# A change to a kernel

A Trainium2 kernel in Tile. Each change is traced through the code before it is run; then its result is given, and at the end why.

## The inputs

From the reference program:

~~~python
D_MODEL = 1024
BATCH = 1
SEQ = 512
DEPTH = 1
HEAD_DIM = 64
FOX_HEADS = 8
NSA_HEADS = 8
NSA_KV_HEADS = 2
CMP_BLOCK = 32
CMP_STRIDE = 16
CMP_HIDDEN = 256
SLC_BLOCK = 64
SLC_TOPK = 16
WINDOW = 512
Q_BLOCK = 128
N_GROUPS = 4
EXPERTS_PER_GROUP = 4
N_EXPERTS = N_GROUPS * EXPERTS_PER_GROUP
TOP_K_IN_GROUP = 2
D_EXPERT = 512
RMS_EPS = 1e-6
NEG_INF = -1e30
FORCE_SCORE = 1e4
FOX_W = FOX_HEADS * HEAD_DIM
NSA_W = NSA_HEADS * HEAD_DIM
NSA_KV_W = NSA_KV_HEADS * HEAD_DIM
IN_COLS = (FOX_W, FOX_W, FOX_W, FOX_HEADS,
           NSA_W, NSA_KV_W, NSA_KV_W, NSA_KV_W, NSA_KV_W, NSA_KV_W, NSA_KV_W, 3 * NSA_HEADS,
           D_MODEL, D_MODEL)
D_IN = sum(IN_COLS)
A_HEADS = 8
A_HEAD_DIM = 64
A_WIDTH = A_HEADS * A_HEAD_DIM
DECAY_LORA = 64
ICLR_LORA = 64
DECAY_SCALE = 0.6065306597
GN_EPS = 64e-5
B_HEADS = 8
QK_NOPE_DIM = 64
QK_ROPE_DIM = 32
V_HEAD_DIM = 64
Q_LORA_RANK = 256
KV_LORA_RANK = 128
B_WIDTH = B_HEADS * V_HEAD_DIM
ROPE_THETA = 10000.0
NORM_EPS = 1e-6
def setup_inputs(seed=0):
    out = dict(first_inputs(seed))
    for name, value in second_inputs(seed + 1).items():
        if name != "x":
            out[name + "_2"] = value
    return out
def setup_inputs(seed=0):
    import zlib
    import numpy as np
    out = dict(_drawn_inputs(seed))
    spreads = {}
    factors = {'fox_q_g': 6.794,
     'fox_k_g': 3.632,
     'nsa_q_g': 7.496,
     'nsa_k_g': 5.155,
     'b_router': 8.0,
     'b_gate_2': 23.002,
     'k_k_2': 47.704,
     'gn_bias_2': 57.281,
     'g_q_2': 8.0,
     'g_kv_2': 6.847,
     'w0_2': 3.307,
     'w_decay_up_2': 5.807,
     'w_iclr_up_2': 2.775,
     'k_a_2': 8.0,
     'gn_gain_2': 8.0}
    for name, (base, spread) in spreads.items():
        noise = np.random.default_rng([zlib.crc32(name.encode()), seed]).standard_normal(out[name].shape)
        drawn = base * np.exp(spread * noise) if base else spread * noise
        out[name] = __import__('jax').numpy.asarray(drawn.astype(out[name].dtype))
    for name, factor in factors.items():
        out[name] = (out[name] * factor).astype(out[name].dtype)
    return out
~~~

## The kernel

This version passes the check below. Parts that the changes do not touch are left out, as marked.

~~~python
import math
from contextlib import ExitStack
import numpy as np
import concourse.bass as bass
import concourse.tile as tile
from concourse import mybir
from concourse._compat import with_exitstack
FT = mybir.dt.float32
FR = mybir.dt.float32r
F16 = mybir.dt.float16
BF = mybir.dt.bfloat16
I32 = mybir.dt.int32
# ... lines 13 to 22 left out
NS = 96
RA = 20
RB = 9
LA, LH, CX, GE = (4,6,3,2)
YB = 2
EM = {mybir.EngineType.PE, mybir.EngineType.DVE, mybir.EngineType.Activation}
PB = 6
# ... lines 30 to 32 left out
class Ctx:
# ... lines 34 to 43 left out
        bufs = {"mm": 2, "s": 2, "pt": 2, "pv": 1, "x": 1}[tag]
# ... lines 45 to 47 left out
    def open_weights(self, es, raw, parts):
        self.wp = es.enter_context(self.tc.tile_pool(name="wp", bufs=1, reuse_waits="tile"))
        self.raw_bufs, self.part_bufs = raw, parts
# ... lines 51 to 85 left out
            wh = self.wp.tile([128, m, n], FR, name="wh", bufs=self.part_bufs)
# ... lines 87 to 95 left out
        nc.tensor.matmul(out, xh, wh, start=start, stop=False)
        nc.tensor.matmul(out, xh, wl, start=False, stop=False)
        nc.tensor.matmul(out, xl, wh, start=False, stop=stop)
# ... lines 99 to 102 left out
    def linear_steps(self, xh, xl, w, c0, n, emit, raws=()):
        K = w.shape[0]
        g = 4 if n <= 256 else 2
        ws, bank = [], {}
        def load(k0):
            ws.extend(self.weight_piece(w[k0:k0 + 128 * g, c0:c0 + n].rearrange("(k p) n -> p k n", p=128), [g, n],
                                        raws[k0 // (128 * g)] if raws else None))
        def product(i, k):
# ... lines 111 to 114 left out
            self.mm3(bank[0], h[:, ts], l[:, ts], *ws[k], k == 0, k == K // 128 - 1)
            if k == K // 128 - 1:
                emit(i, bank[0])
        return ([(max(1, g * n // 512), lambda k0=k0: load(k0)) for k0 in range(0, K, 128 * g)],
                [(3 * n / 2400, lambda i=i, k=k: product(i, k)) for i in range(NT) for k in range(K // 128)])
    def channel_steps(self, xh, xl, w, c0, n, emit):
        K = w.shape[0]
        ws, bank = [], {}
        def load(k0):
            ws.extend(self.weight_piece(w[k0:k0 + 512, c0:c0 + n].rearrange("(k p) n -> p k n", p=128), [4, n]))
        def product(a, k):
# ... lines 126 to 128 left out
            self.mm3(bank[0], *(x[:, 128 * a:128 * a + 128] for x in ws[k]), h, l, k == 0, k == K // 128 - 1)
            if k == K // 128 - 1:
                emit(c0 // 128 + a, bank[0])
        return ([(max(1, 4 * n // 512), lambda k0=k0: load(k0)) for k0 in range(0, K, 512)],
# ... lines 133 to 328 left out
        wh = self.pool.tile([128, 2, n], FR, name="q", bufs=8)
# ... lines 330 to 363 left out
        live = {}
# ... lines 365 to 461 left out
def first_mixer(c, I, at, hh, hl):
# ... lines 463 to 469 left out
        return at.tile([128, NT, 512], FT, name=name, tag=tag, bufs=1)
# ... lines 471 to 496 left out
    def load(j):
        steps[j // 2][0][j % 2][1]()
# ... lines 499 to 516 left out
    wfh = c.wp.tile([128, 8, 32], FR, name="wh", bufs=c.part_bufs)
# ... lines 518 to 523 left out
    load(0)
    halves(0, 0)
    halves(0, 1)
    load(1)
    products(0, 0, 0)
    for i in range(1, NT):
# ... lines 530 to 535 left out
        if i < 3:
            load(i + 1)
# ... lines 538 to 585 left out
        row.append(at.tile([128, S], FT, name="t", bufs=2))
# ... lines 587 to 601 left out
    def up(c0):
        m = {}
        def emit(a, ps):
            nc.vector.scalar_tensor_tensor(m[a], m[a], 1.0, ps, op0=OP.add, op1=OP.mult)
            nc.scalar.dma_start(md[128 * a:128 * a + 128], m[a])
        return {f"a{c0}": c.channel_steps(hh, hl, w_in[:, 2848:], c0, 256, lambda a, ps: m.update({a: opened(ps)})),
                f"u{c0}": c.channel_steps(lambda: ot, None, I["w_fox_up"][0], c0, 256, emit)}
# ... lines 609 to 631 left out
    for c0 in range(0, D, 256):
        jobs |= up(c0)
# ... lines 634 to 726 left out
        self.c, self.at = c, at
# ... lines 728 to 750 left out
        c, nc, at = self.c, self.c.nc, self.at
# ... lines 752 to 771 left out
        c, nc, at = self.c, self.c.nc, self.at
# ... lines 773 to 789 left out
        c, nc, at = self.c, self.c.nc, self.at
# ... lines 791 to 808 left out
        c, nc, at = self.c, self.c.nc, self.at
# ... lines 810 to 848 left out
        c, nc, at = self.c, self.c.nc, self.at
# ... lines 850 to 914 left out
def route(c, I, mh, ml, x2d, td, xp, keep):
# ... lines 916 to 939 left out
    slots = keep.tile([128, NS], BF, name="slots")
    nc.gpsimd.iota(slots, pattern=[[1, NS]], base=1, channel_multiplier=0, allow_small_or_imprecise_dtypes=True)
# ... lines 942 to 1056 left out
    def slot_map(ranks, auxs, b):
        P = []
        for i in range(NT):
            p = sm.tile([128, NS], BF, name="P", bufs=8)
            if b:
                sh = sm.tile([128, 1], FT, name="sh", bufs=4)
                nc.vector.tensor_scalar(sh, ranks(i), -float(NS * b), None, op0=OP.add)
# ... lines 1064 to 1067 left out
        def rest():
            ps = c.bank("x", [NS, 5])
            for i in range(NT):
                nc.tensor.matmul(ps, P[i], auxs(i), start=i == 0, stop=i == NT - 1)
            ix = sm.tile([NS, 1], FT, name="slx")
            nc.vector.tensor_reduce(ix, ps[:, :2], axis=AX.X, op=OP.add)
            to = sm.tile([NS, 1], I32, name="slt", bufs=8)
            nc.vector.tensor_scalar(to, ix, 4096.0, None, op0=OP.add)
            wt = sm.tile([NS, 1], FT, name="slw", bufs=8)
# ... lines 1077 to 1080 left out
def experts(c, I, td, x2d, pools, R, aux, cnt, slot_map):
    nc, tc = c.nc, c.tc
    mo, raws = pools
    def room(name="xe", **kw):
        xe = mo.tile([NS, D], FT, name=name, **kw)
# ... lines 1086 to 1091 left out
    def parts(raw):
        wh = mo.tile([128, 1024], FR, name="wh", bufs=PB)
        wl = mo.tile([128, 1024], FR, name="wl", bufs=PB)
        c.split(wh, wl, raw)
        return wh, wl
    def load(w, n, k, m=None, queue=nc.sync):
        if m is None:
            r = mo.tile([128, 1024], FT, name="rawo", tag="y", bufs=YB)
        else:
            r = (raws if m < RA else mo).tile([128, 1024], FT, name="rawe", bufs=RA if m < RA else RB)
        if n < 2:
            queue.dma_start(r.rearrange("p (a n) -> p a n", a=2),
                              w[256 * k:256 * k + 256].rearrange("(p a) n -> p a n", p=128))
        else:
            queue.dma_start(r, w[128 * k:128 * k + 128])
        return r
    def channels(xe):
        xh = mo.tile([128, 8, NS], FR, name="xh", bufs=1)
        xl = mo.tile([128, 8, NS], FR, name="xl", bufs=1)
        xk = xe.rearrange("n (k p a) -> n k a p", a=2, p=128)
        for q in range(2):
            pt = c.bank("pt", [128, 4, NS])
            for k in range(4):
                nc.tensor.transpose(pt[:, k], xk[:, 2 * q + k // 2, k % 2], c.ident[:NS, :NS])
            c.split(xh[:, 4 * q:4 * q + 4], xl[:, 4 * q:4 * q + 4], pt)
        return xh, xl
    def up(x, p, k, wh, wl):
        for a in range(2):
            ws = slice(512 * a, 512 * a + 512)
            c.mm3(p, x[0][:, 2 * k + a], x[1][:, 2 * k + a], wh[:, ws], wl[:, ws], k + a == 0, k == 3 and a == 1)
    def hidden(p):
        hid = mo.tile([NS, 512], FT, name="hid", bufs=2)
        nc.scalar.activation(hid, p[0], AF.Silu)
        nc.vector.tensor_mul(hid, hid, p[1])
        return hid
    def hidden_channels(hid):
        pt = c.bank("pv", [128, 4, NS])
        for k in range(4):
            nc.tensor.transpose(pt[:, k], hid[:, 128 * k:128 * k + 128], c.ident[:NS, :NS])
        hh = mo.tile([128, 4, NS], FR, name="hh", bufs=2)
        hl = mo.tile([128, 4, NS], FR, name="hl", bufs=2)
        c.split(hh, hl, pt)
        return hh, hl
    def down(h, p, k, wh, wl):
        for a in range(2):
            ws = slice(512 * a, 512 * a + 512)
            c.mm3(p[a], h[0][:, k], h[1][:, k], wh[:, ws], wl[:, ws], k == 0, k == 3)
    def result(p, to, wt):
        y = mo.tile([NS, D], FT, name="y", bufs=YB)
        nc.scalar.activation(y[:, :512], p[0], AF.Copy, scale=wt)
        nc.scalar.activation(y[:, 512:], p[1], AF.Copy, scale=wt)
        nc.gpsimd.indirect_dma_start(out=x2d, out_offset=bass.IndirectOffsetOnAxis(ap=to, axis=0), in_=y, in_offset=None,
                                     bounds_check=S - 1, oob_is_err=False, compute_op=OP.add)
    def banks(tag):
        return [c.bank(tag, [NS, 512]) for _ in range(2)]
    w = [I[n][0] for n in ("w_gate", "w_up", "w_down")]
    pieces = []
    for e in range(17):
        pieces += [(e, n, k) for n in range(2) for k in range(4)] if e < 16 else []
        pieces += [(e - 1, 2, k) for k in range(4)] if e else []
    loaded, split = [], []
    def fetch(n, queue=nc.sync):
        while len(loaded) < min(n, len(pieces)):
            e, m, k = pieces[len(loaded)]
            loaded.append(load(w[m][e], m, k, len(loaded) % (RA + RB), queue))
    def ahead(n):
        while len(split) < min(n, len(pieces)):
            split.append(parts(loaded[len(split)]))
            fetch(len(split) + RA + RB)
    def slot(e):
        return slot_map(lambda i: R[:, i, e:e + 1], lambda i: aux[:, i, e], 0)
    fetch(RA + 6)
    rd = c.dram.tile([16, 128, NT], FT, name="rd")
    ad = c.dram.tile([16, 128, NT * 5], BF, name="ad")
    cnti = mo.tile([128, 1], I32, name="cnti", bufs=1)
    nc.vector.tensor_copy(cnti, cnt)
    at, xe = {}, {}
    rooms = [room(f"xe{a}", bufs=1) for a in range(GE)]
    with tc.manual_schedule(engines={mybir.EngineType.Pool}):
        fetch(RA + 6, nc.gpsimd)
        for e in range(GE):
            at[e] = slot(e)[1]()
            xe[e] = gather(at[e][0], rooms[e])
            if not e:
# ... lines 1176 to 1181 stand in the diff
        nc.gpsimd.tensor_copy(re, R.rearrange("p i e -> p e i"))
        nc.gpsimd.tensor_copy(ae, aux.rearrange("p i e a -> p e i a"))
        nc.sync.dma_start(rd.rearrange("e p i -> p e i"), re)
        nc.sync.dma_start(ad.rearrange("e p a -> p e a"), ae.rearrange("p e i a -> p e (i a)"))
        with tc.For_i(0, 16, 1) as e:
            ev = bass.ds(e, 1)
            r1 = mo.tile([128, NT], FT, name="r1", bufs=1)
            a1 = mo.tile([128, NT, 5], BF, name="a1", bufs=1)
            nc.sync.dma_start(r1, rd[ev].rearrange("e p i -> (e p) i"))
            nc.sync.dma_start(a1.rearrange("p i a -> p (i a)"), ad[ev].rearrange("e p a -> (e p) a"))
            for b in range(1, -(-S // NS)):
                to, wt = slot_map(lambda i: r1[:, i:i + 1], lambda i: a1[:, i], b)[1]()
# ... lines 1194 to 1207 stand in the diff
            if (n, k) == (0, 0):
                p = banks("mm")
            if n < 2:
                up(x[0], p[n], k, *split[j])
            else:
                if k == 0:
                    pd = banks("s" if e < 15 else "mm")
                down(h[e], pd, k, *split[j])
            for m, f in late:
                if m == j:
                    f()
            if (n, k) == (0, 1) and e + GE < 16:
                P, rest = slot(e + GE)
            if (n, k) == (1, 0) and e + GE < 16:
                at[e + GE] = rest()
                xe[e + GE] = gather(at[e + GE][0], rooms[e % GE])
            if (e, n, k) == (15, 0, 2):
                ps = c.bank("x", [NS, S])
                for i in range(NT):
                    nc.tensor.matmul(ps[:, 128 * i:128 * i + 128], P[i], c.identb, start=True, stop=True)
                PT = raws.tile([NS, S], FR, name="rawe", bufs=RA)
                nc.scalar.activation(PT, ps, AF.Copy)
            if (n, k) == (1, 3):
                hid[e] = hidden(p)
                late.append((j + (LH if e < 15 else 2), lambda e=e: h.update({e: hidden_channels(hid[e])})))
                if e < 15:
                    late.append((j + (CX if e else 0), lambda e=e: x.update({0: channels(xe[e + 1])})))
                    if not e:
                        late[-1][1]()
            if (n, k) == (2, 3) and e < 15:
                result(pd, *at[e])
        yh, yl = (raws.tile([NS, D], FR, name="rawe", bufs=RA) for _ in range(2))
        for q in range(2):
            c.split(yh[:, 512 * q:512 * q + 512], yl[:, 512 * q:512 * q + 512], pd[q], at[15][1])
    def combine(i):
        for q in range(2):
            ps = c.bank("s", [128, 512])
            qs = slice(512 * q, 512 * q + 512)
            nc.tensor.matmul(ps, PT[:, 128 * i:128 * i + 128], yh[:, qs], start=True, stop=False)
            nc.tensor.matmul(ps, PT[:, 128 * i:128 * i + 128], yl[:, qs], start=False, stop=True)
            nc.vector.tensor_add(x[i][:, qs], x[i][:, qs], ps)
        nc.gpsimd.dma_start(x2d[128 * i:128 * i + 128], x[i])
    grow = raws.tile([128, D], FT, name="rawe", bufs=RA)
    nc.gpsimd.dma_start(grow, I["g_pre_2"][None, :].to_broadcast([128, D]))
    ws = [raws.tile([128, 2, 416], FT, name="rawe", bufs=RA) for _ in range(4)]
    x = [raws.tile([128, D], FT, name="rawe", bufs=RA) for _ in range(NT)]
    with tc.manual_schedule(engines={mybir.EngineType.SP}):
        for a, k in ((False, 0), (False, 1), (True, 0), (True, 1), (False, 2), (True, 2), (False, 3), (True, 3)):
            if a:
                nc.sync.dma_start(x[k], x2d[128 * k:128 * k + 128])
            else:
                nc.sync.dma_start(ws[k], I["w_in_2"][256 * k:256 * k + 256, 2176:2592].rearrange("(k p) n -> p k n", p=128))
    return x, combine, grow, raws.tile([128, D], FT, name="rawe", bufs=RA), ws
def first_block(c, I, x2d):
    nc, tc = c.nc, c.tc
    left = ExitStack()
    c.open_weights(left, 2, 9)
    c.hp = left.enter_context(tc.tile_pool(name="hp", bufs=1, reuse_waits="tile"))
    hh = c.hp.tile([128, 8, S], FR, name="hh", tag="f16", bufs=2)
    hl = c.hp.tile([128, 8, S], FR, name="hl", tag="f16", bufs=2)
    td = c.dram.tile([S, D], FT, name="td")
    with tc.manual_schedule(engines={mybir.EngineType.PE}):
        with ExitStack() as es:
            c.small(es, "sm1")
            at = es.enter_context(tc.tile_pool(name="at", bufs=1, reuse_waits="tile"))
            mh, ml = first_mixer(c, I, at, hh, hl)
        right = ExitStack()
        rw = right.enter_context(tc.tile_pool(name="rw", bufs=1, side="right", reuse_waits="tile"))
        c.small(right, "sm2", "right")
        with tc.tile_pool(name="xr", bufs=1, side="right", reuse_waits="tile") as xp:
            routed = route(c, I, mh, ml, x2d, td, xp, rw)
    left.close()
    with tc.tile_pool(name="mo", bufs=1, reuse_waits="tile") as mo:
        early = experts(c, I, td, x2d, (mo, rw), *routed)
    return early, right
KAPPA = 0.6065306597
CH = 64
NC = S // CH
def linear_T(c, uh, ul, piece, n, ps):
    for k in range(8):
        c.mm3(ps[:n], *piece[k], uh[:, k], ul[:, k], k == 0, k == 7)
class Rwkv:
    def __init__(self, c, I, rk, pr):
        self.c, self.I, self.rk, self.pr = c, I, rk, pr
# ... lines 1292 to 1309 left out
    def prepare(self, uh, ul, fill, rate):
        c, nc, I, rk, pr = self.c, self.c.nc, self.I, self.rk, self.pr
# ... lines 1312 to 1342 left out
        for p in range(4):
            ws = slice(128 * p, 128 * p + 128)
            out = []
            for (wh, wl), t, b, nm in ((ups[0], tw, "w0", "sw"), (ups[1], ta, "a0", "av")):
                ps = c.bank("s", [128, S])
                nc.tensor.matmul(ps, wh[:, ws], t, start=True, stop=False)
                nc.tensor.matmul(ps, wl[:, ws], t, start=False, stop=True)
# ... lines 1350 to 1817 left out
def second_block(c, I, x2d, early, right, out):
# ... lines 1819 to 1828 left out
    with tc.tile_pool(name="xp2", bufs=1, reuse_waits="tile") as xp, tc.manual_schedule(engines={mybir.EngineType.PE}):
        x, get, grow, scr, ws = early
        c.turned(x, get, lambda: grow, [xp.tile([128, D], FT, name="xg", bufs=2) for _ in range(2)], scr, uh, ul,
                 c.linear_steps(uh, ul, w_in, 2176, 416, lambda i, ps: nc.scalar.activation(zc[:, i], ps, AF.Copy), ws),
# ... lines 1833 to 1839 left out
    def z_a(p):
        ws, bank = [], {}
        def load(k0):
            ws.extend(c.weight_piece(w_in[512 * k0:512 * k0 + 512, 1664 + 128 * p:1792 + 128 * p].rearrange(
                "(k p) n -> p k n", p=128), [4, 128]))
        def product(k):
            if k == 0:
                bank[0] = c.bank("mm", [128, 512])
            c.mm3(bank[0], *ws[k], uh[:, k], ul[:, k], k == 0, k == 7)
# ... lines 1849 to 1852 left out
        return [(1, lambda k=k: load(k)) for k in range(2)], [(0.64, lambda k=k: product(k)) for k in range(8)]
# ... lines 1854 to 1866 left out
    with tc.tile_pool(name="rk", bufs=1, reuse_waits="tile") as rk, ExitStack() as es:
# ... lines 1868 to 1875 left out
        def load(a):
            od2[a] = c2.tile([128, 2, 512], FT, name="od2", tag="zc", bufs=1)
            nc.sync.dma_start(od2[a], od[256 * a:256 * a + 256].rearrange("(i p) n -> p i n", p=128))
# ... lines 1879 to 1886 left out
        def up(c0):
            m = {}
            def emit(a, ps):
                nc.vector.scalar_tensor_tensor(m[a], m[a], 1.0, ps, op0=OP.add, op1=OP.mult)
                nc.scalar.dma_start(md[128 * a:128 * a + 128], m[a])
            return {f"b{c0}": c.channel_steps(uh, ul, w_in[:, 4128:], c0, 256,
                                              lambda a, ps: m.update({a: opened(D // 128 + a, ps)})),
                    f"u{c0}": c.channel_steps(lambda: ot, None, I["w_out_b_2"], c0, 256, emit)}
        c.share = SHARE
        zs = rk.tile([128, 4, S], FT, name="zs", tag="sw", bufs=1)
        with tc.manual_schedule(engines={mybir.EngineType.PE}):
            load(0)
            jobs = {"z0": z_a(0), "z1": z_a(1), "t0": ([], [(1.0, lambda: turn(0)), (1.0, lambda: turn(1)), (0.0, lambda: load(1))]),
                    "z2": z_a(2), "z3": z_a(3), "t1": ([], [(1.0, lambda: turn(2)), (1.0, lambda: turn(3))])}
            for c0 in range(0, D, 256):
                jobs |= up(c0)
# ... lines 1903 to 1958 left out
~~~

## The check

Each version is built for the chip and then run in the instruction-level simulator with its race detector on. The run must end, and the outputs must be finite and agree with the reference within bounds. A version can fail by a data race, a semaphore race, a deadlock, NaN or inf, wrong values, a read of memory that it has not written, or a refusal by the build. The simulator fills memory that was never written with NaN and refuses most reads of bytes that still belong to an earlier tile. Tile gives a tile its slot at its first write; tiles of one tag take their slots in the order in which the code first writes them, while other ready work may be reordered; a deadlock over slots is found when the kernel is built.

## Change 1, to the kernel above

~~~diff
--- before.py
+++ after.py
@@ -1176,6 +1176,7 @@
                 fetch(RA + 9, nc.gpsimd)
         fetch(RA + RB, nc.gpsimd)
         most = nc.values_load(cnti[0:1, 0:1], min_val=0, max_val=S)
+    ahead(LA)
     with tc.If(most > NS):
         re = mo.tile([128, 16, NT], FT, name="re", bufs=1)
         ae = mo.tile([128, 16, NT, 5], BF, name="ae", bufs=1)
@@ -1194,14 +1195,13 @@
                 we = [v[ev].rearrange("e a b -> (e a) b") for v in w]
                 x, p, pd = channels(gather(to, room(tag="y", bufs=YB))), banks("mm"), banks("s")
                 for n in range(3):
-                    ks = [parts(load(we[n], n, k)) for k in range(4)]
                     if n == 2:
                         h = hidden_channels(hidden(p))
                     for k in range(4):
-                        up(x, p[n], k, *ks[k]) if n < 2 else down(h, pd, k, *ks[k])
+                        ws = parts(load(we[n], n, k))
+                        up(x, p[n], k, *ws) if n < 2 else down(h, pd, k, *ws)
                 result(pd, to, wt)
     with tc.manual_schedule(engines=EM):
-        ahead(PB - 1)
         x, hid, h, rest, late = {0: channels(xe[0])}, {}, {}, None, []
         for j, (e, n, k) in enumerate(pieces):
             ahead(j + LA)
~~~

### Trace

1. The hunks.
- Hunk 1 adds `ahead(LA)`, LA = 4, before `with tc.If(most > NS)`. It runs `parts` four times (tags `wh`, `wl` of pool `mo`, `bufs=PB` = 6 each), reads `rawe` tiles and calls `fetch`.
- Hunk 2 replaces the list `ks` of four `parts(load(...))` with one `ws = parts(load(we[n], n, k))` inside the k loop. It touches tags `wh`, `wl`, `y` (YB = 2) and banks `mm`, `s`, `pv`.
- Hunk 3 removes `ahead(PB - 1)` from the `manual_schedule(engines=EM)` block.

2. `ahead(4)` by hand. `loaded` holds RA + RB = 29 pieces after `fetch(RA + RB, nc.gpsimd)`. Indices 0..19 sit in `raws` (20 slots), 20..28 in `mo` (9 slots). Trip 1 does `parts(loaded[0])`, then `fetch(30)` loads piece 29 with m = 29 % 29 = 0, into `raws`. Trips 2..4 split pieces 1..3 and load pieces 30..32 with m = 1..3. Can a new load lack a slot? Piece 29 needs a slot of the full `raws` tag, which `c.split(wh, wl, raw)` of piece 0 frees. That split stands before the `If` and needs only the load of piece 0 and a free `wh`/`wl` slot. All six are free, so each of the four loads has its release in the same region.

3. Slots held across the `If`. `split[0..3]` hold 4 of 6 `wh` slots and 4 of 6 `wl` slots. Their readers are `up(x[0], p[n], k, *split[j])`, j = 0..3, after the `If`, whose block is scheduled as one unit. Two slots per tag remain inside it. The old list of four would not have fitted, which makes hunk 2 decisive. Both pool tags are shared: `parts` is the same function in both places.

4. Inner loop with two slots, b = 1..5 (`-(-512 // 96)` = 6). For n = 0, k = 0: load, split into free slot A, `up` reads it. At k = 1 slot B is taken. At k = 2 the split waits for A, released by the matmuls of k = 0. Those need `x` and A, both written earlier in the code, and the bank `p[0]`. Every release depends only on earlier code, so no cycle forms.

5. n = 2 in the new order. `h = hidden_channels(hidden(p))` now precedes the loads of `w_down`. `hidden` reads `p[0]` and `p[1]`, finished by `k == 3 and a == 1` of n = 0 and 1. Then k = 0..3 split and `down` into `pd`, with `k == 0` starting and `k == 3` stopping. The first split of n = 2 waits for the slot of (1, 2), whose `up` does not depend on `h`. The accumulation order and flags are as before, so the sums are the same.

6. Tag `y`, two slots. `room(tag="y")` takes one and is released by the transposes in `channels`. The `rawo` tiles rotate, each released by its split. `result` takes `y` after the last split. Could a `rawo` load hold both slots while its split waits? Both loads wait on splits, which wait on earlier matmuls, which need no `y` slot. At the next b, `room` waits on the split of (2, 3) or on the scatter of `y`; both complete independently.

7. Across trips of `For_i(0, 16, 1)`. All tiles made in the body are read in the body, and the back edge drains. The four held pairs and pieces 4..32 in `rawe` are neither written nor read there. The body uses no `rawe` tag, since `load` with `m is None` takes tag `y`. Nothing in the body can claim a held slot, as the held tiles' readers come later.

8. Hunk 3. At j = 0, `ahead(0 + 4)` finds `len(split)` = 4 and does nothing. At j = 1, `ahead(5)` splits piece 4 and fetches piece 33. From there the state matches the old code, which had 5 after j = 1. `split[j]` exists for every j, up to the last, j = 203 - no: pieces number 16·8 + 16·4 = 192, last j = 191, capped by `min(n, len(pieces))`. Live pairs at trip j are j..j+3, four of six. `channels(xe[0])` now comes first on the manual queues and needs `xe[0]`, gathered before the `If`.

9. Engines and values. `c.split` has its body left out, and its operands keep their shape and dtype. The moved splits and the four `nc.sync` loads leave the manual block and sit in an automatically scheduled region after `values_load`. `wh`/`wl` are written there before the first read at j = 0, with ordering from tile dependencies. Whether the branch runs or is skipped, those bytes stay intact. Slot counts per tag are unchanged, so space does not grow.

10. Weighing. The only fault in reach is a slot deadlock at build, with two `wh`/`wl` slots left inside the `If`. The line `ws = parts(load(we[n], n, k))`, followed at once by its `up` or `down`, frees each slot before the split two trips later needs it. The riskiest new access is the read of `split[0..3]` after the branch, closed by the held slots. The version is expected to pass.

Verdict before the run: it passes the check (chance of passing: 82 in 100).

### Result

The version deadlocked.

~~~text
DeadlockException: Deadlock detected!
Tile wh_6800 (needed by I-6723, BassTileConditionalBlock from kernel.py::1180) is waiting for a slot of tag 'wh' (without tag= or offset=, a tile's tag is its name) of pool 'mo' (bufs=6); only 4 of that tag's slots are held (by wh_6699, wh_6705, wh_6711, wh_6717), but this control-flow block can't start until as many are free as its body uses.
Tile rawe_7846 (needed by I-7847, InstDMACopy from kernel.py::1103) is waiting for a slot of tag 'rawe' (without tag= or offset=, a tile's tag is its name) of pool 'rw' (bufs=20); all of that tag's slots are held by rawe_6580, rawe_6582, rawe_6584, rawe_6586, rawe_6588, rawe_6590, rawe_6592, rawe_6594, rawe_6596, rawe_6598, rawe_6600, rawe_6602, rawe_6604, rawe_6606, rawe_6608, rawe_6610, rawe_6703, rawe_6709, rawe_6715, rawe_6721.
Tile rawe_8117 (needed by I-8118, InstDMACopy from kernel.py::1103) is waiting for a slot of tag 'rawe' (without tag= or offset=, a tile's tag is its name) of pool 'mo' (bufs=9); all of that tag's slots are held by rawe_6612, rawe_6614, rawe_6616, rawe_6618, rawe_6620, rawe_6622, rawe_6656, rawe_6658, rawe_6660.
If the tiles on a line above must be live at the same time, raise bufs= for their tag or give some of them another tag.
  line 1955, in kernel: with tile.TileContext(nc) as tc:
~~~

## Trying a fix

The first message line says that the `If` block needs `wh` slots of pool `mo` (bufs=6) while 4 are held. The added `ahead(LA)` holds them: `split[0..3]` are read only by `up` after the block. Two remain. The block must find free, at its start, all the slots its body uses, though each `ws` is read at once. The holders' readers stand behind the block, so neither moves. Both `rawe` lines (20 and 9 held) follow: those pieces are split after the block. `wl` has the same slip. The repair gives the body two slots of its own without more space: tags of LA and PB - LA slots divide the same six.

~~~diff
--- before.py
+++ after.py
@@ -1090,7 +1090,7 @@
                                      bounds_check=S - 1, oob_is_err=False)
         return xe
-    def parts(raw):
-        wh = mo.tile([128, 1024], FR, name="wh", bufs=PB)
-        wl = mo.tile([128, 1024], FR, name="wl", bufs=PB)
+    def parts(raw, v="w", bufs=LA):
+        wh = mo.tile([128, 1024], FR, name=f"{v}h", bufs=bufs)
+        wl = mo.tile([128, 1024], FR, name=f"{v}l", bufs=bufs)
         c.split(wh, wl, raw)
         return wh, wl
@@ -1199,5 +1199,5 @@
                         h = hidden_channels(hidden(p))
                     for k in range(4):
-                        ws = parts(load(we[n], n, k))
+                        ws = parts(load(we[n], n, k), "v", PB - LA)
                         up(x, p[n], k, *ws) if n < 2 else down(h, pd, k, *ws)
                 result(pd, to, wt)
~~~

Tags `vh` and `vl` have two slots each and no holder outside the block, so the body can use both and the block can start. The main loop keeps four: the split of piece j + 3 waits for the matmuls of piece j - 1, which stand earlier. The total stays six per kind, so space does not grow. A second held tag, such as `slt` with four of eight held, could still hinder the block; the passing kernel held it likewise. Chance of passing: 83 in 100.

The patched version passed the check.

The run confirms that separate tags cure the fault for the check; the patched version was not run on a chip. It keeps both aims: four pairs split before the `If` and one pair per `k` inside. It gives up sharing: the main loop has four slots per tag instead of six, the body two. Whether hunk 2 is needed was not tested alone. "`slt` with four of eight held" is false: GE is 2, so `at` holds two.

## Why change 1 failed

The rule comes from the build's message: this control-flow block can't start until as many `wh` slots are free as its body uses, and the waiting tile counts against the block, not against its place in the loop. Before the change, `ahead(PB - 1)` stood after the `If`, so no pair was held on entry. The message does not print how many slots the body uses; with four of six held, it is more than two.

On a chip. The build stops while the instructions are being ordered, so no program exists and nothing reaches a chip.

The trace in hindsight. Step 3 reached the right place: it counted the held pairs and noted that the block "is scheduled as one unit". It then concluded "Two slots per tag remain inside it" and called hunk 2 decisive, which is false: with hunk 2 in place the block still could not start. Step 4 ran the loop on "slot A" and "slot B", an order that holds inside the body but says nothing of entry to it. Its "no cycle forms" is therefore false: the block waits for held slots whose readers wait for the block.

The printed code showed the exposure: 5·3·4 = 60 `parts` calls in the body on a tag with `bufs=PB`, so that it could use up to six slots, and holders whose readers follow the block. Step 7's "Nothing in the body can claim a held slot" missed that the block waits on those slots.

Step 10 named the slot deadlock as the only fault in reach and closed it on the per-k line. The patched version leaves that line's order as it was and changes the tag, so that no slot of `vh` or `vl` is held on entry. The counts in steps 2 and 8 hold.

To carry over. When a change moves tile writes ahead of a control-flow block such as `tc.If` and their readers stay after it, check whether the body allocates from the same tag. For a tag whose tiles in the body are all made there, like `wh` here, the block starts only when as many slots are free as its body uses, so short lifetimes inside the body do not show that the leftover slots suffice.
